# A change to a kernel

A Trainium2 kernel in Tile for eight cores. Each change is traced through the code before it is run; then its result is given, and at the end why.

## The inputs

From the reference program:

~~~python
D_MODEL = 1024
BATCH = 1
SEQ = 1024
DEPTH = 1
GRID_W = 64
CTX_LEN = 256
D_MIX = D_MODEL
HG_WIDTH = D_MIX // 2
HG_HEAD_DIM = 128
HG_HEADS = HG_WIDTH // HG_HEAD_DIM
HG_EXPAND = 128
HG_KDIM = HG_HEADS * HG_EXPAND
POOL_WIDTH = D_MIX - HG_WIDTH
POOL_WINDOWS = (2, 4, 8, 16)
POOL_GROUP = POOL_WIDTH // len(POOL_WINDOWS)
IN_COLS = 2 * HG_KDIM + HG_KDIM + 2 * HG_WIDTH + POOL_WIDTH
CHUNK = 64
N_EXPERTS = 32
TOP_K = 4
D_FF = D_MODEL
SWIGLU_LIMIT = 7.0
SWIGLU_ALPHA = 1.702
MOE_BLOCK = 128
EPS = 1e-6
kernel_name = "hybrid_hgrn2_pool_moe_dit_block"
_drawn_inputs = setup_float32
def setup_float32(seed: int = 0) -> dict:
    key = jax.random.key(0)
    ks = jax.random.split(key, 26)
    L, D, E, F = DEPTH, D_MODEL, N_EXPERTS, D_FF
    nrm = lambda k, s, sc: jax.random.normal(k, s, jnp.float32) * sc
    return {
        "x": nrm(ks[0], (BATCH, SEQ, D), 1.0),
        "c": nrm(ks[1], (BATCH, D), 1.0),
        "ctx": nrm(ks[2], (BATCH, CTX_LEN, D), 1.0),
        "c_ctx": nrm(ks[3], (D,), 1.0),
        "w_ada": nrm(ks[4], (L, D, 6 * D), 0.5 / math.sqrt(D)),
        "b_ada": nrm(ks[5], (L, 6 * D), 0.02),
        "g_pre_mix": 1.0 + nrm(ks[6], (L, D), 0.02),
        "g_post_mix": 1.0 + nrm(ks[7], (L, D), 0.02),
        "g_pre_ffn": 1.0 + nrm(ks[8], (L, D), 0.02),
        "g_post_ffn": 1.0 + nrm(ks[9], (L, D), 0.02),
        "w_in": nrm(ks[10], (L, D, IN_COLS), 1.0 / math.sqrt(D)),
        "w_out": nrm(ks[11], (L, D_MIX, D), 1.0 / math.sqrt(D_MIX)),
        "hgrn_lb_logits": nrm(ks[12], (L + 1, 2, HG_KDIM), 0.1),
        "hgrn_norm": 1.0 + nrm(ks[13], (L, HG_WIDTH), 0.02),
        "pool_w": nrm(ks[14], (L, len(POOL_WINDOWS), POOL_GROUP, POOL_GROUP), 1.0 / math.sqrt(POOL_GROUP)),
        "pool_scale": 1.0 + nrm(ks[15], (L, POOL_WIDTH), 0.1),
        "w_router": nrm(ks[16], (L, D, E), 1.0 / math.sqrt(D)),
        "b_router": nrm(ks[17], (L, E), 0.01),
        "w_gate": nrm(ks[18], (L, E, D, F), 1.0 / math.sqrt(D)),
        "b_gate": nrm(ks[19], (L, E, F), 0.01),
        "w_up": nrm(ks[20], (L, E, D, F), 1.0 / math.sqrt(D)),
        "b_up": nrm(ks[21], (L, E, F), 0.01),
        "w_down": nrm(ks[22], (L, E, F, D), 1.0 / math.sqrt(F)),
        "b_down": nrm(ks[23], (L, E, D), 0.01),
    }
def setup_float32(seed=0):
    import zlib
    import numpy as np
    out = dict(_drawn_inputs(seed))
    spreads = {}
    factors = {'ctx': 6.955,
     'c_ctx': 8.0,
     'g_pre_mix': 3.838,
     'g_post_mix': 3.349,
     'g_post_ffn': 8.0,
     'hgrn_lb_logits': 8.0,
     'hgrn_norm': 5.713,
     'b_router': 3.001,
     'b_gate': 8.0,
     'b_up': 8.0,
     'b_down': 8.0}
    for name, (base, spread) in spreads.items():
        noise = np.random.default_rng([zlib.crc32(name.encode()), seed]).standard_normal(out[name].shape)
        drawn = base * np.exp(spread * noise) if base else spread * noise
        out[name] = __import__('jax').numpy.asarray(drawn.astype(out[name].dtype))
    for name, factor in factors.items():
        out[name] = (out[name] * factor).astype(out[name].dtype)
    return out
def setup_inputs():
    return {k: jnp.asarray(v).astype(jnp.bfloat16) for k, v in setup_float32(0).items()}
~~~

## The kernel

This version passes the check below. Parts that the changes do not touch are left out, as marked.

~~~python
import numpy as np
import concourse.bass as bass
from concourse import mybir
F32 = mybir.dt.float32
F16 = mybir.dt.float16
BF = mybir.dt.bfloat16
I32 = mybir.dt.int32
ACT = mybir.ActivationFunctionType
OP = mybir.AluOpType
ALL8 = ("core_a", "core_b", "hbm")
GROUPS = [list(range(8))]
ds = bass.ds
# ... lines 13 to 26 stand in the diff
        def win(n, i):
            lo, hi = max(0, min(n, i - w // 2)), max(0, min(n, i - w // 2 + w))
            return lo, hi
        for p in range(128):
            c = 63 - p % 64
            for c2 in range(64):
# ... lines 33 to 42 left out
def mixer(tc, ins, nc, P, dbg):
    pid = nc.partition_id()
    dirv = pid // 4
    head = pid % 4
    keep = P["keep"]
    V, S, G, T = nc.vector, nc.scalar, nc.gpsimd, nc.tensor
    A = P["mixa"]
    hpg = tc.sbuf_pool(name="hp", bufs=1, side="right")
    HP = hpg.__enter__()
    with tc.sbuf_pool(name="mixx", bufs=1, side="right") as X:
        ij = keep.tile([128, 256], F32, name="ij")
        G.memset(ij[:], 1.0)
        G.affine_select(ij[:, 0:128], ij[:, 0:128], pattern=[[1, 128]], compare_op=OP.is_equal, fill=0.0, base=0, channel_multiplier=-1)
        G.affine_select(ij[:, 128:256], ij[:, 128:256], pattern=[[1, 128]], compare_op=OP.is_equal, fill=0.0, base=-127, channel_multiplier=1)
        ij16 = keep.tile([128, 256], F16, name="ij16")
        V.tensor_copy(ij16[:], ij[:])
        idb = keep.tile([128, 128], BF, name="idb")
        V.tensor_copy(idb[:], ij[:, 0:128])
        negj = A.tile([128, 128], F16, name="negj")
        V.tensor_scalar(negj[:], ij[:, 128:256], -1.0, None, op0=OP.mult)
        nhalf = keep.tile([128, 16], F32, name="nhalf")
# ... lines 64 to 69 left out
        att = A.tile([128, 8, 128], F16, name="att")
        G.memset(att[:], 0.0)
        va = X.tile([32, 128], BF, name="va")
        vb = X.tile([32, 128], BF, name="vb")
        G.memset(vb[:], 0.0)
        nc.scalar.dma_start(out=va[0:8, :], in_=ins["c"][0, :].rearrange("(a b) -> a b", b=128))
        nc.scalar.dma_start(out=va[8:16, :], in_=ins["c_ctx"][:].rearrange("(a b) -> a b", b=128))
        nc.scalar.dma_start(out=va[16:24, :], in_=ins["g_pre_mix"][0, :].rearrange("(a b) -> a b", b=128))
        nc.scalar.dma_start(out=va[24:26, :], in_=ins["b_ada"][0, ds(pid * 256, 256)].rearrange("(a b) -> a b", b=128))
        nc.scalar.dma_start(out=va[26:30, :], in_=ins["b_ada"][0, ds(pid * 512 + 2048, 512)].rearrange("(a b) -> a b", b=128))
        nc.scalar.dma_start(out=va[30:32, :], in_=ins["hgrn_lb_logits"][:, ds(dirv, 1), ds(head * 128, 128)].rearrange("l o k -> (l o) k"))
        wa1 = X.tile([128, 8, 256], BF, name="wa1")
        nc.sync.dma_start(out=wa1[:], in_=ins["w_ada"][0, :, ds(pid * 256, 256)].rearrange("(k p) c -> p k c", p=128))
        xt = []
        for b in range(10):
            t = X.tile([128, 1024], BF, name="xt", bufs=10)
            if b < 2:
                nc.sync.dma_start(out=t[:], in_=ins["ctx"][0, ds((dirv * (1 - 2 * b) + b) * 128, 128), :])
            else:
                c = b - 2
                nc.sync.dma_start(out=t[:], in_=ins["x"][0, ds((dirv * (7 - 2 * c) + c) * 128, 128), :])
            xt.append(t)
        win = HP.tile([128, 8, 512], BF, name="win")
        for i, col in enumerate((head * 128 + dirv * 512 + 512, head * 128, head * 128 + 1536, head * 128 + dirv * 512 + 2048)):
            nc.sync.dma_start(out=win[:, :, i * 128:(i + 1) * 128], in_=ins["w_in"][0, :, ds(col, 128)].rearrange("(k p) c -> p k c", p=128))
        nc.scalar.dma_start(out=vb[0:8, :], in_=ins["g_post_mix"][0, :].rearrange("(a b) -> a b", b=128))
        nc.scalar.dma_start(out=vb[8:16, :], in_=ins["g_pre_ffn"][0, :].rearrange("(a b) -> a b", b=128))
        nc.scalar.dma_start(out=vb[16:24, :], in_=ins["g_post_ffn"][0, :].rearrange("(a b) -> a b", b=128))
        nc.scalar.dma_start(out=vb[24:28, :], in_=ins["hgrn_norm"][0, :].rearrange("(a b) -> a b", b=128))
        nc.scalar.dma_start(out=vb[28:29, :], in_=ins["pool_scale"][:, ds(head * 128, 128)])
        tabs = nc.inline_tensor(pool_tables(), name="pool_tables")
        tab = A.tile([128, 192], F32, name="tab")
        nc.scalar.dma_start(out=tab[:], in_=tabs[ds(head, 1), :, :].rearrange("o p c -> (o p) c"))
        wpool = A.tile([128, 128], BF, name="wpool")
# ... lines 104 to 112 stand in the diff
        with tc.psum_pool(name="psA", bufs=2) as ps:
            pv = ps.tile([128, 64], BF, name="pv", bufs=1)
            T.transpose(pv[:, 0:32], va[:], idb[0:32, 0:32])
            V.tensor_copy(colv[:], pv[:, 0:32])
            sg0 = X.tile([128, 16], F32, name="sg0")
            S.activation(sg0[:], colv[:, 0:16], ACT.Sigmoid)
            sc = X.tile([128, 16], F16, name="sc")
            V.tensor_tensor(sc[:], colv[:, 0:16], sg0[:], op=OP.mult)
            scv = sc[:].rearrange("p (j k) -> p k j", j=2)
            pm = ps.tile([128, 16], F32, name="pm", bufs=1)
            for j in range(2):
                for k in range(8):
                    T.matmul(pm[:, 2 * j:2 * j + 2], wa1[:, k, j * 128:(j + 1) * 128], scv[:, k, :], start=(k == 0), stop=(k == 7))
            mine1 = X.tile([128, 4], F32, name="mine1")
            for j in range(2):
                V.tensor_scalar(mine1[:, 2 * j:2 * j + 2], pm[:, 2 * j:2 * j + 2], colv[:, 24 + j:25 + j], None, op0=OP.add)
            mod1 = A.tile([128, 8, 4], F32, name="mod1")
            with tc.collective(replica_groups=GROUPS, shared_outs=[mod1[:]], sems=1) as cc:
                (recv,) = cc.sems
                n = cc.remote_dma_broadcast_einops(mod1[:], mine1[:], remote_sem=recv, repeat="R p f -> S p R f")
                cc.wait_inc(recv, n, acquire=[mod1[:]])
            m1v = mod1[:].rearrange("p r (j s) -> p s (r j)", s=2)
            scl = A.tile([128, 2, 8], F32, name="scl")
            for s in range(2):
                V.scalar_tensor_tensor(scl[:, s, :], m1v[:, s, 8:16], 1.0, colv[:, 16:24], op0=OP.add, op1=OP.mult)
            shv = A.tile([128, 2, 8], F32, name="shv")
            V.tensor_copy(shv[:], m1v[:, :, 0:8])
            ss = X.tile([128, 10], F32, name="ss")
            rst = X.tile([128, 10], F32, name="rst")
            pss = []
            for b in range(10):
                if b % 2 == 0:
                    junk = X.tile([128, 1024], BF, name="junka", bufs=1)
                    S.activation(junk[:], xt[b][:], ACT.Square, accum_out=ss[:, b:b + 1])
# ... lines 147 to 149 left out
            for lo, hi in ((0, 2), (2, 6), (6, 10)):
# ... lines 151 to 158 left out
                for k in range(8):
                    pt = ps.tile([128, 512], F32, name="pt", bufs=4)
                    for i, b in enumerate(range(lo, hi)):
                        T.matmul(pt[:, i * 128:(i + 1) * 128], xt[b][:, k * 128:(k + 1) * 128], pss[b][:], start=True, stop=True)
                    o = hT[:, k, lo * 128:hi * 128]
                    if k % 2 == 0:
                        S.activation(o, pt[:, 0:w], ACT.Identity, bias=shv[:, src, k:k + 1], scale=scl[:, src, k:k + 1])
                    else:
                        V.tensor_scalar(o, pt[:, 0:w], scl[:, src, k:k + 1], shv[:, src, k:k + 1], op0=OP.mult, op1=OP.add)
            pv2 = ps.tile([128, 64], BF, name="pv", bufs=1)
            T.transpose(pv2[:, 0:32], vb[0:32, :], idb[0:32, 0:32])
            V.tensor_copy(colb[:], pv2[:, 0:32])
            lb = A.tile([128, 4], F32, name="lb")
            V.tensor_tensor(lb[:, 3:4], colv[:, 30:31], colv[:, 31:32], op=OP.subtract)
            S.activation(lb[:, 0:1], lb[:, 3:4], ACT.Sigmoid)
            V.tensor_scalar(lb[:, 1:2], lb[:, 0:1], -1.0, 1.0, op0=OP.mult, op1=OP.add)
            V.tensor_scalar(lb[:, 2:3], lb[:, 1:2], -1.0, None, op0=OP.mult)
            pm2 = ps.tile([128, 16], F32, name="pm", bufs=1)
            for j in range(4):
                for k in range(8):
                    T.matmul(pm2[:, j:j + 1], wa2[:, k, j * 128:(j + 1) * 128], scv[:, k, 0:1], start=(k == 0), stop=(k == 7))
            mine2 = X.tile([128, 4], F32, name="mine2")
            V.tensor_tensor(mine2[:], pm2[:, 0:4], colv[:, 26:30], op=OP.add)
            mod2 = X.tile([128, 8, 4], F32, name="mod2")
            with tc.collective(replica_groups=GROUPS, shared_outs=[mod2[:]], sems=1) as cc:
                (recv,) = cc.sems
                n = cc.remote_dma_broadcast_einops(mod2[:], mine2[:], remote_sem=recv, repeat="R p f -> S p R f")
                cc.wait_inc(recv, n, acquire=[mod2[:]])
            m2 = mod2[:].rearrange("p r j -> p (r j)")
            vec4 = X.tile([128, 32], F32, name="vec4")
            V.tensor_tensor(vec4[:, 0:8], m2[:, 0:8], colb[:, 0:8], op=OP.mult)
            V.scalar_tensor_tensor(vec4[:, 8:16], m2[:, 16:24], 1.0, colb[:, 8:16], op0=OP.add, op1=OP.mult)
            V.tensor_copy(vec4[:, 16:24], m2[:, 8:16])
# ... lines 192 to 203 stand in the diff
        Apool = BQ.tile([128, 8, 16, 64], F16, name="Apool")
        for j in range(8):
            G.tensor_tensor(Apool[:, j, :, :], tab[:, 0:64].unsqueeze(1).broadcast_to([128, 16, 64]),
                            tab[:, 64 + j * 16:64 + (j + 1) * 16].unsqueeze(2).broadcast_to([128, 16, 64]), op=OP.mult)
        sig = BP.tile([128, 1280], F32, name="sig")
        kk = BP.tile([128, 1280], F32, name="kk")
        bb = BP.tile([128, 1408], F32, name="bb")
        ones = BP.tile([128, 512], F32, name="ones")
        q32 = BP.tile([128, 1024], F32, name="q32")
        qsg = BQ.tile([128, 1024], F32, name="qsg")
# ... lines 214 to 220 stand in the diff
            for lo, hi in ((0, 256), (256, 768), (768, 1280)):
                w = hi - lo
                pf = ps.tile([128, 512], F32, name="pf")
                for k in range(8):
                    T.matmul(pf[:, 0:w], win[:, k, 0:128], hT[:, k, lo:hi], start=(k == 0), stop=(k == 7))
                S.activation(sig[:, lo:hi], pf[:, 0:w], ACT.Sigmoid)
            for i in range(2):
                pq = ps.tile([128, 512], F32, name="pf")
                for k in range(8):
                    T.matmul(pq[:], win[:, k, 128:256], hT[:, k, 256 + i * 512:768 + i * 512], start=(k == 0), stop=(k == 7))
                S.activation(qsg[:, i * 512:(i + 1) * 512], pq[:], ACT.Sigmoid)
                V.tensor_tensor(q32[:, i * 512:(i + 1) * 512], pq[:], qsg[:, i * 512:(i + 1) * 512], op=OP.mult)
            for b in range(10):
                w = 128 if b < 2 else 256
                pv = ps.tile([128, 256], F32, name="pvv", bufs=3)
                for k in range(8):
                    T.matmul(pv[:, 0:w], hT[:, k, b * 128:(b + 1) * 128], win[:, k, 256:256 + w], start=(k == 0), stop=(k == 7))
                V.tensor_copy(v16[:, b, :], pv[:, 0:128])
                if b >= 2:
                    S.activation(sendgz[:, b - 2, 0:128], pv[:, 128:256], ACT.Sigmoid)
                    S.copy(u16[:, b - 2, :], pv[:, 128:256])
            mT = BQ.tile([128, 1024], F16, name="mT")
            for hf in range(2):
                pp = ps.tile([128, 512], F32, name="pf")
                for j in range(8):
                    T.matmul(pp[:], u16[:, j, :], Apool[:, j, hf * 8:(hf + 1) * 8, :].rearrange("p r c -> p (r c)"), start=(j == 0), stop=False, skip_group_check=True)
                for nb in range(4):
                    j = 7 - (hf * 4 + nb)
                    T.matmul(pp[:, nb * 128:(nb + 1) * 128], u16[:, j, :], negj[:], start=False, stop=(nb == 3), skip_group_check=True)
                S.copy(mT[:, hf * 512:(hf + 1) * 512], pp[:])
                pz = ps.tile([128, 512], F32, name="pf")
                T.matmul(pz[:], wpool[:], mT[:, hf * 512:(hf + 1) * 512], start=True, stop=True)
                S.mul(sendgz[:, hf * 4:(hf + 1) * 4, 128:256], pz[:].rearrange("p (s t) -> p s t", t=128), colb[:, 28:29])
        with tc.collective(replica_groups=GROUPS, shared_outs=[recvgz[:]], sems=1) as cc:
            (recv,) = cc.sems
            n = cc.remote_dma_broadcast_einops(recvgz[:], sendgz[:], remote_sem=recv, rearrange="R p S f -> S p R f")
            cc.wait_inc(recv, n, acquire=[recvgz[:]])
# ... lines 258 to 260 left out
    wout = WO.tile([128, 8, 1024], BF, name="wout")
    for q in range(4):
        nc.sync.dma_start(out=wout[:, 2 * q:2 * q + 2, :], in_=ins["w_out"][0, q * 256:(q + 1) * 256, :].rearrange("(k p) c -> p k c", p=128))
    with tc.sbuf_pool(name="bg", bufs=1, reuse_waits="tile", side="right") as B:
        q16 = B.tile([128, 1024], F16, name="q16")
        k16 = B.tile([128, 1280], F16, name="k16")
        qin = B.tile([128, 1024], F16, name="qin")
        kout = B.tile([128, 1280], F16, name="kout")
        qd = B.tile([128, 1024], F32, name="qd")
# ... lines 270 to 276 stand in the diff
        pieces = ((0, 256), (256, 768), (768, 1280))
        for lo, hi in pieces:
            S.activation(bx[:, lo:hi], sig[:, lo:hi], ACT.Ln, bias=lb[:, 0:1], scale=lb[:, 1:2])
            V.tensor_scalar(kk[:, lo:hi], sig[:, lo:hi], lb[:, 2:3], lb[:, 1:2], op0=OP.mult, op1=OP.add)
            V.tensor_tensor_scan(bx[:, lo:hi], ones[:, 0:hi - lo], bx[:, lo:hi], bb[:, 127 + lo:128 + lo], op0=OP.mult, op1=OP.add)
        for lo, hi in pieces:
# ... lines 283 to 286 left out
            G.tensor_tensor(tq[:, 0:w].rearrange("p (c t) -> p c t", t=128), bch[:, :, 127:128].broadcast_to([128, n, 128]), bch, op=OP.subtract)
            te = B.tile([128, 512], F16, name="te", bufs=3)
            S.activation(te[:, 0:w], tq[:, 0:w], ACT.Exp)
# ... lines 290 to 292 left out
            V.tensor_tensor(td[:, 0:n].unsqueeze(2), bch[:, :, 127:128], b0, op=OP.subtract)
            S.activation(dec[:, lo // 128:hi // 128], td[:, 0:n], ACT.Exp)
# ... lines 295 to 297 left out
            G.tensor_copy(q16[:, xl:xh], q32[:, xl:xh])
            G.tensor_copy(k16[:, lo:hi], kk[:, lo:hi])
            tq = B.tile([128, 512], F32, name="tq", bufs=3)
            V.tensor_tensor(tq[:].rearrange("p (c t) -> p c t", t=128), bch, b0.broadcast_to([128, n, 128]), op=OP.subtract)
            te = B.tile([128, 512], F16, name="te", bufs=3)
            S.activation(te[:], tq[:], ACT.Exp)
            V.tensor_tensor(qin[:, xl:xh], q16[:, xl:xh], te[:], op=OP.mult)
            for l, h in enumerate((64, 32, 16)):
                nb = w // (2 * h)
                bl = bx[:, lo:hi].rearrange("p (n s t) -> p n s t", s=2, t=h)
                ref = bl[:, :, 0, h - 1:h].broadcast_to([128, nb, h])
# ... lines 309 to 329 left out
        with tc.psum_pool(name="psC", bufs=2) as ps:
            for g in ((0, 1), (2, 3, 4, 5), (6, 7, 8, 9)):
                pt = ps.tile([128, 512], F16, name="pkt", bufs=1)
# ... lines 333 to 364 left out
        with tc.collective(replica_groups=GROUPS, shared_outs=[recvo[:]], sems=1) as cc:
            (recv,) = cc.sems
            n = cc.remote_dma_broadcast_einops(recvo[:], sendo[:], remote_sem=recv, rearrange="R p S f -> S p R f")
            cc.wait_inc(recv, n, acquire=[recvo[:]])
# ... lines 369 to 376 left out
    x2 = keep.tile([128, 1024], F32, name="x2")
    with tc.sbuf_pool(name="mixo", bufs=1, reuse_waits="tile", side="right") as A, tc.psum_pool(name="psD", bufs=1) as ps:
        po = ps.tile([128, 512], F32, name="po")
        T.matmul(po[:], ij16[:, 0:128], recvo[:, 0:4, :].rearrange("p r f -> p (r f)"), start=True, stop=False)
        T.matmul(po[:], ij16[:, 128:256], recvo[:, 4:8, :].rearrange("p r f -> p (r f)"), start=False, stop=True)
        so = A.tile([128, 8], F32, name="so")
        junk = A.tile([128, 512], F32, name="junk")
        for h in range(4):
            S.activation(junk[:, h * 128:(h + 1) * 128], po[:, h * 128:(h + 1) * 128], ACT.Square, accum_out=so[:, h:h + 1])
        V.tensor_scalar(so[:, 0:4], so[:, 0:4], 1.0 / 128, 1e-6, op0=OP.mult, op1=OP.add)
        G.tensor_tensor(so[:, 4:8], so[:, 0:4], nhalf[:, 0:4], op=OP.pow)
        m = A.tile([128, 512], F16, name="m")
        for h in range(4):
            V.scalar_tensor_tensor(m[:, h * 128:(h + 1) * 128], po[:, h * 128:(h + 1) * 128], so[:, 4 + h:5 + h], recvgz[:, h, 0:128], op0=OP.mult, op1=OP.mult)
        pt = ps.tile([128, 512], F16, name="ptm")
        for h in range(4):
            T.transpose(pt[:, h * 128:(h + 1) * 128], m[:, h * 128:(h + 1) * 128], ij16[:, 0:128])
        mixT = A.tile([128, 4, 128], F16, name="mixT")
        for h in range(4):
            V.tensor_scalar(mixT[:, h, :], pt[:, h * 128:(h + 1) * 128], colb[:, 24 + h:25 + h], None, op0=OP.mult)
        py = ps.tile([128, 1024], F32, name="py")
        for n in range(2):
            for k in (4, 5, 6, 7, 0, 1, 2, 3):
                l = mixT[:, k, :] if k < 4 else recvgz[:, k, 128:256]
                T.matmul(py[:, n * 512:(n + 1) * 512], l, wout[:, k, n * 512:(n + 1) * 512], start=(k == 4), stop=(k == 3))
        st = A.tile([128, 8], F32, name="st")
        junk2 = A.tile([128, 1024], F32, name="junk2")
        for n in range(2):
            S.activation(junk2[:, n * 512:(n + 1) * 512], py[:, n * 512:(n + 1) * 512], ACT.Square, accum_out=st[:, n:n + 1])
        V.tensor_tensor(st[:, 2:3], st[:, 0:1], st[:, 1:2], op=OP.add)
        V.tensor_scalar(st[:, 2:3], st[:, 2:3], 1.0 / 1024, 1e-6, op0=OP.mult, op1=OP.add)
        G.tensor_tensor(st[:, 3:4], st[:, 2:3], nhalf[:, 0:1], op=OP.pow)
        t1 = A.tile([128, 1024], F32, name="t1")
        for n in range(2):
            sl = slice(n * 512, (n + 1) * 512)
            V.scalar_tensor_tensor(t1[:, sl], py[:, sl], st[:, 3:4], vbc[:, sl], op0=OP.mult, op1=OP.mult)
            V.tensor_tensor(x2[:, sl], t1[:, sl], xown[:, sl], op=OP.add)
            S.activation(junk2[:, sl], x2[:, sl], ACT.Square, accum_out=st[:, 4 + n:5 + n])
# ... lines 415 to 421 stand in the diff
            V.tensor_tensor(h2[:, sl], t1[:, sl], vbc[:, 2048 + n * 512:2560 + n * 512], op=OP.add)
        if dbg:
# ... lines 424 to 443 stand in the diff
            (recv,) = cc.sems
            n = cc.remote_dma_broadcast_einops(hg[:], h16[:], remote_sem=recv, repeat="R p f -> S (R p) f")
            cc.wait_inc(recv, n, acquire=[hg[:]])
        wr = M.tile([128, 8, 32], F32, name="wr")
        wrb = M.tile([128, 8, 32], BF, name="wrb")
        nc.scalar.dma_start(out=wrb[:], in_=ins["w_router"][0].rearrange("(k p) e -> p k e", p=128))
        G.tensor_copy(wr[:], wrb[:])
        brb = M.tile([1, 32], BF, name="brb")
        nc.scalar.dma_start(out=brb[:], in_=ins["b_router"][:, :])
        ones16 = M.tile([128, 128], F16, name="ones16")
# ... lines 454 to 474 stand in the diff
        lg = M.tile([128, 32], F32, name="lg")
        V.tensor_copy(lg[:], pl[:, 0:32])
        t8 = M.tile([128, 8], F32, name="t8")
        i8 = M.tile([128, 8], mybir.dt.uint32, name="i8")
# ... lines 479 to 494 stand in the diff
        V.scalar_tensor_tensor(gw[:], gw[:], nm[:, 2:3], sel[:], op0=OP.mult, op1=OP.add)
        gall = M.tile([128, 8, 32], F32, name="gall")
        with tc.collective(replica_groups=GROUPS, shared_outs=[gall[:]], sems=1, stream="g") as cc:
# ... lines 498 to 562 stand in the diff
                S.activation(sg[:], g[:], ACT.Sigmoid, scale=1.702)
                u = M.tile([128, 512], F16, name="u", bufs=2)
                V.tensor_scalar(u[:], pu[:].rearrange("p a b -> p (a b)"), 7.0, -7.0, op0=OP.min, op1=OP.max)
                ug = M.tile([128, 512], F16, name="ug", bufs=2)
# ... lines 567 to 585 stand in the diff
    with tc.sbuf_pool(name="fin", bufs=1, reuse_waits="tile", side="right") as F, tc.psum_pool(name="psF", bufs=1) as ps:
        ry = F.tile([128, 8, 1024], BF, name="ry")
        with tc.collective(replica_groups=GROUPS, shared_outs=[ry[:]], sems=1) as cc:
            (recv,) = cc.sems
            n = cc.remote_dma_broadcast_einops(ry[:], yd[0:1024, :], remote_sem=recv, rearrange="R (S p) f -> S p R f")
            cc.wait_inc(recv, n, acquire=[ry[:]])
        py = ps.tile([128, 1024], F32, name="py")
        for n in range(2):
            for r in range(8):
                T.matmul(py[:, n * 512:(n + 1) * 512], ij16[:, 0:128], ry[:, r, n * 512:(n + 1) * 512], start=(r == 0), stop=(r == 7))
        st = F.tile([128, 8], F32, name="st")
        junk = F.tile([128, 1024], F32, name="junk")
        for n in range(2):
            S.activation(junk[:, n * 512:(n + 1) * 512], py[:, n * 512:(n + 1) * 512], ACT.Square, accum_out=st[:, n:n + 1])
        V.tensor_tensor(st[:, 2:3], st[:, 0:1], st[:, 1:2], op=OP.add)
        V.tensor_scalar(st[:, 2:3], st[:, 2:3], 1.0 / 1024, 1e-6, op0=OP.mult, op1=OP.add)
        G.tensor_tensor(st[:, 3:4], st[:, 2:3], P["nhalf"][:, 0:1], op=OP.pow)
        t1 = F.tile([128, 1024], F32, name="t1")
# ... lines 604 to 610 stand in the diff
            (recv,) = cc.sems
            n = cc.remote_dma_broadcast_einops(fin[:], ob[:], remote_sem=recv, repeat="R p f -> S p R f")
            cc.wait_inc(recv, n, acquire=[fin[:]])
        nc.sync.dma_start(out=outs[0][0].rearrange("(r p) f -> p r f", p=128), in_=fin[:])
def kernel(tc, ins, outs, dbgset=None):
    nc = tc.nc
    dbg = None
    if dbgset is not None:
        def dbg(name, ap, shape, dt):
            t = nc.dram_tensor("dbg_" + name, shape, dt)
            dbgset.append("dbg_" + name)
            if len(ap.shape) == 3:
                ap = ap.rearrange("p a b -> p (a b)")
            nc.sync.dma_start(out=t[:, :], in_=ap)
    with tc.sbuf_pool(name="keep", bufs=1, side="left") as keep, tc.tile_pool(name="dram", bufs=1, space=bass.MemoryType.DRAM) as dram:
        P = {"keep": keep, "dram": dram}
        with tc.sbuf_pool(name="wts", bufs=NW, side="left") as wp, tc.sbuf_pool(name="late", bufs=1, side="left") as late:
# ... lines 628 to 646 stand in the diff
~~~

## The check

Each version is built for the chip and then run in the instruction-level simulator with its race detector on. The run must end, and the outputs must be finite and agree with the reference within bounds. A version can fail by a data race, a semaphore race, a deadlock, NaN or inf, wrong values, a read of memory that it has not written, or a refusal by the build. The simulator fills memory that was never written with NaN and refuses most reads of bytes that still belong to an earlier tile. Tile gives a tile its slot at its first write; tiles of one tag take their slots in the order in which the code first writes them, while other ready work may be reordered; a deadlock over slots is found when the kernel is built.

## Change 1, to the kernel above

~~~diff
--- before.py
+++ after.py
@@ -13,14 +13,7 @@
 NW = 5
 NW2 = 3
 def input_shard_spec():
-    return {
-        "w_gate": (None, ALL8, None, None),
-        "w_up": (None, ALL8, None, None),
-        "w_down": (None, ALL8, None, None),
-        "b_gate": (None, ALL8, None),
-        "b_up": (None, ALL8, None),
-        "b_down": (None, ALL8, None),
-    }
+    return {}
 def pool_tables():
     out = np.zeros((4, 128, 64 + 128), np.float32)
     for g, w in enumerate((2, 4, 8, 16)):
@@ -104,9 +97,9 @@
         nc.scalar.dma_start(out=wpool[:], in_=ins["pool_w"][0, ds(head, 1), :, :].rearrange("o p c -> (o p) c"))
         wa2 = X.tile([128, 8, 512], BF, name="wa2")
         nc.sync.dma_start(out=wa2[:], in_=ins["w_ada"][0, :, ds(pid * 512 + 2048, 512)].rearrange("(k p) c -> p k c", p=128))
-        xown = P["late"].tile([128, 1024], BF, name="xown")
+        xown = P["mixa"].tile([128, 1024], BF, name="xown")
         nc.sync.dma_start(out=xown[:], in_=ins["x"][0, ds(pid * 128, 128), :])
-        P["prefetch"]()
+        P["prefetch"](pid)
         hT = HP.tile([128, 8, 1280], F16, name="hT")
         colv = A.tile([128, 32], F32, name="colv")
         colb = keep.tile([128, 32], F32, name="colb")
@@ -192,12 +185,14 @@
             V.tensor_tensor(vec4[:, 24:32], m2[:, 24:32], colb[:, 16:24], op=OP.mult)
             pr = ps.tile([32, 128], F32, name="pv", bufs=1)
             T.transpose(pr[:], vec4[:], ij[:, 0:128])
-            rows = X.tile([32, 128], F16, name="rows")
+            rows = X.tile([32, 128], F32, name="rows")
             V.tensor_copy(rows[:], pr[:])
-            rdram = P["dram"].tile([32, 128], F16, name="rdram")
+            rdram = P["dram"].tile([32, 128], F32, name="rdram")
             nc.scalar.dma_start(out=rdram[:], in_=rows[:])
-            vbc = P["late"].tile([128, 4096], F16, name="vbc")
-            nc.scalar.dma_start(out=vbc[:], in_=rdram[:].rearrange("a b -> (a b)").unsqueeze(0).broadcast_to([128, 4096]))
+            vbc = A.tile([128, 3072], F32, name="vbc")
+            nc.scalar.dma_start(out=vbc[:], in_=rdram[0:24, :].rearrange("a b -> (a b)").unsqueeze(0).broadcast_to([128, 3072]))
+            v4 = P["late"].tile([128, 1024], F32, name="v4")
+            nc.scalar.dma_start(out=v4[:], in_=rdram[24:32, :].rearrange("a b -> (a b)").unsqueeze(0).broadcast_to([128, 1024]))
     bpg = tc.sbuf_pool(name="bp", bufs=1, reuse_waits="tile", side="left")
     BP = bpg.__enter__()
     with tc.sbuf_pool(name="bq", bufs=1, reuse_waits="tile", side="right") as BQ:
@@ -214,7 +209,7 @@
         v16 = BP.tile([128, 10, 128], F16, name="v16")
         u16 = BQ.tile([128, 8, 128], F16, name="u16")
         sendgz = BP.tile([128, 8, 256], F16, name="sendgz")
-        recvgz = P["late"].tile([128, 8, 256], F16, name="recvgz")
+        recvgz = P["mixa"].tile([128, 8, 256], F16, name="recvgz")
         G.memset(ones[:], 1.0)
         G.memset(bb[:, 127:128], 0.0)
         with tc.psum_pool(name="psB", bufs=2) as ps:
@@ -270,7 +265,7 @@
         kd = B.tile([128, 1024], F32, name="kd")
         lev = [B.tile([128, 1024], F16, name=f"lev{l}") for l in range(3)]
         sendo = B.tile([128, 8, 128], F16, name="sendo")
-        recvo = P["late"].tile([128, 8, 128], F16, name="recvo")
+        recvo = P["mixa"].tile([128, 8, 128], F16, name="recvo")
         dec = B.tile([128, 16], F32, name="dec")
         koT = B.tile([128, 10, 128], F16, name="koT")
         bx = bb[:, 128:1408]
@@ -415,7 +410,7 @@
         V.tensor_tensor(st[:, 6:7], st[:, 4:5], st[:, 5:6], op=OP.add)
         V.tensor_scalar(st[:, 6:7], st[:, 6:7], 1.0 / 1024, 1e-6, op0=OP.mult, op1=OP.add)
         G.tensor_tensor(st[:, 7:8], st[:, 6:7], nhalf[:, 0:1], op=OP.pow)
-        h2 = P["late"].tile([128, 1024], F32, name="h2")
+        h2 = P["keep"].tile([128, 1024], F32, name="h2")
         for n in range(2):
             sl = slice(n * 512, (n + 1) * 512)
             V.scalar_tensor_tensor(t1[:, sl], x2[:, sl], st[:, 7:8], vbc[:, 1024 + n * 512:1536 + n * 512], op0=OP.mult, op1=OP.mult)
@@ -424,20 +419,14 @@
             dbg("x2", x2[:], [128, 1024], F32)
             dbg("h2", h2[:], [128, 1024], F32)
     wog.__exit__(None, None, None)
-    P.update(pid=pid, x2=x2, h2=h2, vbc=vbc, ij=ij, ij16=ij16, idb=idb, nhalf=nhalf)
+    P.update(pid=pid, x2=x2, h2=h2, v4=v4, ij=ij, ij16=ij16, idb=idb, nhalf=nhalf)
 def moe(tc, ins, outs, nc, P, dbg):
     V, S, G, T = nc.vector, nc.scalar, nc.gpsimd, nc.tensor
     keep, late, dram = P["keep"], P["late"], P["dram"]
-    h2, x2, vbc, ij, ij16 = P["h2"], P["x2"], P["vbc"], P["ij"], P["ij16"]
-    pid, wt = P["pid"], P["wt"]
-    NB = 8
+    h2, x2, v4, ij, ij16 = P["h2"], P["x2"], P["v4"], P["ij"], P["ij16"]
+    pid, wt, yd = P["pid"], P["wt"], P["yd"]
     with tc.sbuf_pool(name="wts2", bufs=NW2, reuse_waits="tile", side="right") as w2p, tc.sbuf_pool(name="moe", bufs=1, reuse_waits="tile", side="right") as M, tc.psum_pool(name="psE", bufs=1) as ps:
-        P["load_rest"](w2p)
         hg = dram.tile([1024, 1024], F16, name="hg")
-        yd = dram.tile([1152, 1024], BF, name="yd")
-        zt = M.tile([128, 1024], BF, name="zt")
-        G.memset(zt[:], 0.0)
-        nc.scalar.dma_start(out=yd[:].rearrange("(a p) f -> p a f", p=128), in_=zt[:].unsqueeze(1).broadcast_to([128, 9, 1024]))
         h16 = M.tile([128, 1024], F16, name="h16")
         S.copy(h16[:], h2[:])
         with tc.collective(replica_groups=GROUPS, shared_outs=[hg[:]], sems=1, stream="h") as cc:
@@ -454,21 +443,35 @@
         G.memset(ones16[:], 1.0)
         upper = M.tile([128, 128], F16, name="upper")
         G.affine_select(upper[:], ones16[:], pattern=[[1, 128]], compare_op=OP.is_gt, fill=0.0, base=0, channel_multiplier=-1)
+        ind = M.tile([4, 512], F16, name="ind")
+        G.memset(ind[:], 1.0)
+        G.affine_select(ind[:], ind[:], pattern=[[1, 512]], compare_op=OP.is_ge, fill=0.0, base=0, channel_multiplier=-128)
+        G.affine_select(ind[:], ind[:], pattern=[[-1, 512]], compare_op=OP.is_ge, fill=0.0, base=127, channel_multiplier=128)
         iota1 = M.tile([128, 1024], F16, name="iota1")
         G.iota(iota1[:], pattern=[[1, 1024]], base=1, channel_multiplier=0, allow_small_or_imprecise_dtypes=True)
         iop = M.tile([128, 1], F32, name="iop")
         G.iota(iop[:], pattern=[[0, 1]], base=1024, channel_multiplier=1, allow_small_or_imprecise_dtypes=True)
+        io8 = M.tile([128, 8], F32, name="io8")
+        G.iota(io8[:], pattern=[[1, 8]], base=0, channel_multiplier=0, allow_small_or_imprecise_dtypes=True)
         seg = M.tile([128, 4, 8], F32, name="seg")
         G.memset(seg[:], 1.0)
         G.memset(seg[:, :, 0:1], 0.0)
+        vals = M.tile([128, 4, 8, 3], F16, name="vals")
+        G.iota(vals[:, :, :, 0:1], pattern=[[0, 4], [128, 8], [0, 1]], base=0, channel_multiplier=1, allow_small_or_imprecise_dtypes=True)
+        G.memset(vals[:, :, :, 1:2], 1.0)
+        iota0 = M.tile([128, 32], F32, name="iota0")
+        G.iota(iota0[:], pattern=[[1, 32]], base=0, channel_multiplier=0, allow_small_or_imprecise_dtypes=True)
         hr = M.tile([128, 8, 128], F32, name="hr")
-        pl = ps.tile([128, 64], F32, name="pl")
+        pl = ps.tile([128, 128], F32, name="pl")
         for hf in range(2):
             pt = ps.tile([128, 512], F32, name="mm", bufs=4)
             for i in range(4):
                 k = hf * 4 + i
                 T.transpose(pt[:, i * 128:(i + 1) * 128], h2[:, k * 128:(k + 1) * 128], ij[:, 0:128])
-            V.tensor_copy(hr[:, hf * 4:(hf + 1) * 4, :].rearrange("p a b -> p (a b)"), pt[:])
+            if hf == 0:
+                V.tensor_copy(hr[:, hf * 4:(hf + 1) * 4, :].rearrange("p a b -> p (a b)"), pt[:])
+            else:
+                S.copy(hr[:, hf * 4:(hf + 1) * 4, :].rearrange("p a b -> p (a b)"), pt[:])
         for k in range(8):
             T.matmul(pl[:, 0:32], hr[:, k, :], wr[:, k, :], start=(k == 0), stop=False)
         T.matmul(pl[:, 0:32], ones16[0:1, :], brb[:], start=False, stop=True)
@@ -479,16 +482,14 @@
         V.max_with_indices(t8[:], i8[:], lg[:])
         i8f = M.tile([128, 8], F32, name="i8f")
         V.tensor_copy(i8f[:], i8[:])
-        sel = M.tile([128, 32], F32, name="sel")
-        V.tensor_scalar(sel[:], iota1[:, 0:32], -1.0, i8f[:, 0:1], op0=OP.add, op1=OP.is_equal)
-        iota0 = M.tile([128, 32], F32, name="iota0")
-        V.tensor_scalar(iota0[:], iota1[:, 0:32], -1.0, None, op0=OP.add)
-        for j in range(1, 4):
-            V.scalar_tensor_tensor(sel[:], iota0[:], i8f[:, j:j + 1], sel[:], op0=OP.is_equal, op1=OP.add)
         nm = M.tile([128, 4], F32, name="nm")
         V.tensor_scalar(nm[:, 0:1], t8[:, 0:1], -1.0, None, op0=OP.mult)
         ex = M.tile([128, 32], F32, name="ex")
         S.activation(ex[:], lg[:], ACT.Exp, bias=nm[:, 0:1])
+        sel = M.tile([128, 32], F32, name="sel")
+        V.tensor_scalar(sel[:], iota0[:], i8f[:, 0:1], None, op0=OP.is_equal)
+        for j in range(1, 4):
+            V.scalar_tensor_tensor(sel[:], iota0[:], i8f[:, j:j + 1], sel[:], op0=OP.is_equal, op1=OP.add)
         gw = M.tile([128, 32], F32, name="gw")
         V.scalar_tensor_tensor(gw[:], ex[:], 1.0, sel[:], op0=OP.mult, op1=OP.mult, accum_out=nm[:, 1:2])
         V.reciprocal(nm[:, 2:3], nm[:, 1:2])
@@ -498,65 +499,95 @@
             (recv,) = cc.sems
             n = cc.remote_dma_broadcast_einops(gall[:], gw[:], remote_sem=recv, repeat="R p f -> S p R f")
             cc.wait_inc(recv, n, acquire=[gall[:]])
+        m32 = M.tile([128, 8, 32], F16, name="m32")
+        V.tensor_scalar(m32[:], gall[:], 0.5, None, op0=OP.is_gt)
+        for b in range(8):
+            T.matmul(pl[:, 64:96], ones16[:], m32[:, b, :], start=(b == 0), stop=(b == 7))
+        c32 = M.tile([128, 8, 4], F32, name="c32")
+        V.tensor_copy(c32[:].rearrange("p a b -> p (a b)"), pl[:, 64:96])
+        key = M.tile([128, 2, 8], F32, name="key")
+        V.tensor_reduce(key[:, 0, :], c32[:, :, 0:3], axis=mybir.AxisListType.X, op=OP.add)
+        V.scalar_tensor_tensor(key[:, 0, :], key[:, 0, :], 8.0, io8[:], op0=OP.mult, op1=OP.add)
+        V.scalar_tensor_tensor(key[:, 1, :].unsqueeze(2), c32[:, :, 3:4], 8.0, io8[:].unsqueeze(2), op0=OP.mult, op1=OP.add)
+        cmp = M.tile([128, 8, 8], F32, name="cmp")
+        V.tensor_tensor(cmp[:], key[:, 1, :].unsqueeze(1).broadcast_to([128, 8, 8]), key[:, 1, :].unsqueeze(2).broadcast_to([128, 8, 8]), op=OP.is_lt)
+        rk = M.tile([128, 32], F32, name="rk")
+        V.tensor_reduce(rk[:, 0:8], cmp[:], axis=mybir.AxisListType.X, op=OP.add)
+        mykey = M.tile([128, 1], F32, name="mykey")
+        V.tensor_copy(mykey[:], key[:, 0, ds(pid, 1)])
+        V.tensor_scalar(rk[:, 8:16], key[:, 0, :], mykey[:, 0:1], 0.0, op0=OP.is_gt, op1=OP.add, accum_out=rk[:, 16:17])
+        V.scalar_tensor_tensor(rk[:, 24:32], rk[:, 0:8], rk[:, 16:17], io8[:], op0=OP.is_equal, op1=OP.mult, accum_out=rk[:, 17:18])
+        dxi = M.tile([1, 1], I32, name="dxi")
+        V.tensor_scalar(dxi[:], rk[0:1, 17:18], 4.0, 3.0, op0=OP.mult, op1=OP.add)
+        dx = nc.values_load(dxi[0:1, 0:1], engines=[mybir.EngineType.SP, mybir.EngineType.Activation, mybir.EngineType.DVE], min_val=3, max_val=31)
         g4 = M.tile([128, 4, 8], F32, name="g4")
-        V.tensor_copy(g4[:], gall[:, :, ds(pid * 4, 4)].rearrange("p b e -> p e b"))
+        V.tensor_copy(g4[:, 0:3, :], gall[:, :, ds(pid * 4, 3)].rearrange("p b e -> p e b"))
+        V.tensor_copy(g4[:, 3:4, :], gall[:, :, ds(dx, 1)].rearrange("p b e -> p e b"))
         m4 = M.tile([128, 4, 8], F16, name="m4")
-        V.tensor_scalar(m4[:], g4[:], 0.5, None, op0=OP.is_gt)
         inc = M.tile([128, 4, 8], F32, name="inc")
-        V.tensor_tensor_scan(inc[:].rearrange("p e b -> p (e b)"), seg[:].rearrange("p e b -> p (e b)"), m4[:].rearrange("p e b -> p (e b)"), 0.0, op0=OP.mult, op1=OP.add)
         exc = M.tile([128, 4, 8], F16, name="exc")
-        V.tensor_tensor(exc[:], inc[:], m4[:], op=OP.subtract)
         lastc = M.tile([128, 4], F16, name="lastc")
-        V.tensor_copy(lastc[:].unsqueeze(2), inc[:, :, 7:8])
-        T.matmul(pl[:, 32:64], upper[:], m4[:].rearrange("p e b -> p (e b)"), start=True, stop=False)
-        T.matmul(pl[:, 32:64], ones16[:], exc[:].rearrange("p e b -> p (e b)"), start=False, stop=True)
         pos1 = M.tile([128, 4, 8], F32, name="pos1")
-        V.scalar_tensor_tensor(pos1[:].rearrange("p e b -> p (e b)"), pl[:, 32:64], 1.0, m4[:].rearrange("p e b -> p (e b)"), op0=OP.add, op1=OP.mult)
+        cnt = M.tile([1, 4], I32, name="cnt")
         pc = ps.tile([128, 16], F32, name="pc")
-        T.matmul(pc[:, 0:4], ones16[:], lastc[:], start=True, stop=True)
-        cnt = M.tile([1, 4], I32, name="cnt")
-        V.tensor_copy(cnt[:], pc[0:1, 0:4])
-        vals = M.tile([128, 4, 8, 3], F16, name="vals")
-        G.iota(vals[:, :, :, 0:1], pattern=[[0, 4], [128, 8], [0, 1]], base=0, channel_multiplier=1, allow_small_or_imprecise_dtypes=True)
-        G.memset(vals[:, :, :, 1:2], 1.0)
-        V.tensor_tensor(vals[:, :, :, 2:3], g4[:].unsqueeze(3), m4[:].unsqueeze(3), op=OP.subtract)
+        for a, b in ((0, 3), (3, 4)):
+            f = lambda t: t[:, a:b, :].rearrange("p e b -> p (e b)")
+            V.tensor_scalar(m4[:, a:b, :], g4[:, a:b, :], 0.5, None, op0=OP.is_gt)
+            V.tensor_tensor_scan(f(inc), f(seg), f(m4), 0.0, op0=OP.mult, op1=OP.add)
+            V.tensor_tensor(f(exc), f(inc), f(m4), op=OP.subtract)
+            V.tensor_copy(lastc[:, a:b].unsqueeze(2), inc[:, a:b, 7:8])
+            T.matmul(pl[:, 32 + 8 * a:32 + 8 * b], upper[:], f(m4), start=True, stop=False)
+            T.matmul(pl[:, 32 + 8 * a:32 + 8 * b], ones16[:], f(exc), start=False, stop=True)
+            V.scalar_tensor_tensor(f(pos1), pl[:, 32 + 8 * a:32 + 8 * b], 1.0, f(m4), op0=OP.add, op1=OP.mult)
+            T.matmul(pc[:, a:b], ones16[:], lastc[:, a:b], start=True, stop=True)
+            V.tensor_copy(cnt[:, a:b], pc[0:1, a:b])
+            V.tensor_tensor(vals[:, a:b, :, 2:3], g4[:, a:b, :].unsqueeze(3), m4[:, a:b, :].unsqueeze(3), op=OP.subtract)
         bias = []
         for e in range(4):
-            bt = M.tile([1, 3, 1024], BF, name="bgu", bufs=2)
-            for i, nme in enumerate(("b_gate", "b_up", "b_down")):
-                nc.scalar.dma_start(out=bt[:, i, :], in_=ins[nme][:, e, :])
-            bias.append(bt)
-        def block(e, sb):
-            wg, wu, wd = wt(e)
+            bgu = M.tile([4, 2, 2, 128], BF, name="bgu", bufs=2)
+            bd = M.tile([1, 1024], BF, name="bd", bufs=2)
+            ei = dx if e == 3 else pid * 4 + e
+            for i, nme in enumerate(("b_gate", "b_up")):
+                nc.scalar.dma_start(out=bgu[:, i, :, :], in_=ins[nme][:, ds(ei, 1), :].rearrange("a b (h i f) -> i (a b h) f", h=2, i=4))
+            nc.scalar.dma_start(out=bd[:], in_=ins["b_down"][:, ds(ei, 1), :].rearrange("a b f -> a (b f)"))
+            bias.append((bgu, bd))
+        nvs = [nc.values_load(cnt[0:1, e:e + 1], min_val=0, max_val=1024) for e in range(4)]
+        P["load_rest"](w2p, dx)
+        def prep(e, sb, nb=4):
             pc = ps.tile([128, 16], F32, name="pc")
             for b in range(8):
                 oh = M.tile([128, 128], F16, name="oh", bufs=3)
                 V.tensor_scalar(oh[:], iota1[:, sb * 128:(sb + 1) * 128], pos1[:, e, b:b + 1], None, op0=OP.is_equal)
                 T.matmul(pc[:, 0:3], oh[:], vals[:, e, b, :], start=(b == 0), stop=(b == 7))
-            sl = M.tile([128, 8], F32, name="sl", bufs=2)
+            sl = M.tile([128, 8], F32, name="sl", bufs=nb)
             V.tensor_copy(sl[:, 0:3], pc[:, 0:3])
             V.tensor_scalar(sl[:, 3:4], sl[:, 1:2], -1.0, 1.0, op0=OP.mult, op1=OP.add)
             V.scalar_tensor_tensor(sl[:, 4:5], sl[:, 3:4], iop[:, 0:1], sl[:, 0:1], op0=OP.mult, op1=OP.add)
-            ix = M.tile([128, 1], I32, name="ix", bufs=2)
+            ix = M.tile([128, 1], I32, name="ix", bufs=nb)
             V.tensor_copy(ix[:], sl[:, 4:5])
-            xg = M.tile([128, 1024], F16, name="xg", bufs=2)
+            xg = M.tile([128, 1024], F16, name="xg", bufs=3)
             G.memset(xg[:], 0.0)
             G.indirect_dma_start(out=xg[:], out_offset=None, in_=hg[:], in_offset=bass.IndirectOffsetOnAxis(ap=ix[:, 0:1], axis=0), bounds_check=1023, oob_is_err=False)
-            pt = ps.tile([128, 1024], F16, name="pxt", bufs=1)
+            pt = ps.tile([128, 1024], F16, name="pxt", bufs=2)
             for k in range(8):
                 T.transpose(pt[:, k * 128:(k + 1) * 128], xg[:, k * 128:(k + 1) * 128], ij16[:, 0:128])
-            xgT = M.tile([128, 8, 128], F16, name="xgT", bufs=2)
+            xgT = M.tile([128, 8, 128], F16, name="xgT", bufs=nb)
             V.tensor_copy(xgT[:].rearrange("p a b -> p (a b)"), pt[:])
+            return sl, ix, xgT
+        def compute(e, pr):
+            sl, ix, xgT = pr
+            wg, wu, wd = wt(e)
+            bgu, bd = bias[e]
             hT = M.tile([128, 8, 128], F16, name="hTe", bufs=2)
             for hf in range(2):
                 pg = ps.tile([128, 4, 128], F32, name="mm", bufs=4)
                 pu = ps.tile([128, 4, 128], F32, name="mm", bufs=4)
                 for pp, w, bi in ((pg, wg, 0), (pu, wu, 1)):
+                    T.matmul(pp[:].rearrange("p a b -> p (a b)"), bgu[:, bi, hf, :], ind[:], start=True, stop=False, skip_group_check=True)
                     for i in range(4):
                         f = hf * 4 + i
                         for k in range(8):
-                            T.matmul(pp[:, i, :], w[:, k, f * 128:(f + 1) * 128], xgT[:, k, :], start=(k == 0), stop=False)
-                        T.matmul(pp[:, i, :], bias[e][:, bi, f * 128:(f + 1) * 128], ones16[0:1, :], start=False, stop=True)
+                            T.matmul(pp[:, i, :], w[:, k, f * 128:(f + 1) * 128], xgT[:, k, :], start=False, stop=(i == 3 and k == 7), skip_group_check=True)
                 g = M.tile([128, 512], F32, name="g", bufs=2)
                 V.tensor_scalar(g[:], pg[:].rearrange("p a b -> p (a b)"), 7.0, None, op0=OP.min)
                 sg = M.tile([128, 512], F16, name="sg", bufs=2)
@@ -567,19 +598,25 @@
                 V.scalar_tensor_tensor(ug[:], u[:], 1.0, g[:], op0=OP.add, op1=OP.mult)
                 V.tensor_tensor(hT[:, hf * 4:(hf + 1) * 4, :].rearrange("p a b -> p (a b)"), ug[:], sg[:], op=OP.mult)
             y = M.tile([128, 1024], BF, name="y", bufs=2)
+            pd = [ps.tile([128, 512], F32, name="mm", bufs=4) for n in range(2)]
             for n in range(2):
-                pd = ps.tile([128, 512], F32, name="mm", bufs=4)
-                for k in range(8):
-                    T.matmul(pd[:], hT[:, k, :], wd[:, k, n * 512:(n + 1) * 512], start=(k == 0), stop=False)
-                T.matmul(pd[:], ones16[0:1, :], bias[e][:, 2, n * 512:(n + 1) * 512], start=False, stop=True)
-                S.mul(y[:, n * 512:(n + 1) * 512], pd[:], sl[:, 2:3])
+                T.matmul(pd[n][:], ones16[0:1, :], bd[:, n * 512:(n + 1) * 512], start=True, stop=False)
+            for kh in range(2):
+                for n in range(2):
+                    for k in range(kh * 4, kh * 4 + 4):
+                        T.matmul(pd[n][:], hT[:, k, :], wd[:, k, n * 512:(n + 1) * 512], start=False, stop=(k == 7))
+            for n in range(2):
+                S.mul(y[:, n * 512:(n + 1) * 512], pd[n][:], sl[:, 2:3])
             G.indirect_dma_start(out=yd[:], out_offset=bass.IndirectOffsetOnAxis(ap=ix[:, 0:1], axis=0), in_=y[:], in_offset=None, bounds_check=1151, oob_is_err=True, compute_op=OP.add)
+        pr = [prep(0, 0), prep(0, 1)]
         for e in range(4):
-            block(e, 0)
-            nv = nc.values_load(cnt[0:1, e:e + 1], min_val=0, max_val=1024)
+            p0, p1 = pr
+            if e < 3:
+                pr = [prep(e + 1, 0), prep(e + 1, 1)]
+            compute(e, p0)
             def rest(sb):
-                with tc.If(nv > 128 * sb):
-                    block(e, sb)
+                with tc.If(nvs[e] > 128 * sb):
+                    compute(e, p1 if sb == 1 else prep(e, sb, 4))
                     if sb < 7:
                         rest(sb + 1)
             rest(1)
@@ -604,7 +641,7 @@
         ob = F.tile([128, 1024], BF, name="ob")
         for n in range(2):
             sl = slice(n * 512, (n + 1) * 512)
-            V.scalar_tensor_tensor(t1[:, sl], py[:, sl], st[:, 3:4], vbc[:, 3072 + n * 512:3584 + n * 512], op0=OP.mult, op1=OP.mult)
+            V.scalar_tensor_tensor(t1[:, sl], py[:, sl], st[:, 3:4], v4[:, sl], op0=OP.mult, op1=OP.mult)
             V.tensor_tensor(ob[:, sl], t1[:, sl], x2[:, sl], op=OP.add)
         fin = F.tile([128, 8, 1024], BF, name="fin")
         with tc.collective(replica_groups=GROUPS, shared_outs=[fin[:]], sems=1) as cc:
@@ -628,19 +665,32 @@
             P["late"] = late
             names = [(e, n) for e in range(4) for n in ("w_gate", "w_up", "w_down")]
             tiles = {}
-            def load(i, pool):
+            chain = []
+            sync = mybir.DependencyInfo(mybir.DependencyClass.Sync, mybir.DependencyReason.DATA)
+            def load(i, pool, pid, dx=None):
                 e, nme = names[i]
                 t = pool.tile([128, 8, 1024], BF, name="w")
-                for q in range(4):
-                    nc.sync.dma_start(out=t[:, 2 * q:2 * q + 2, :], in_=ins[nme][0, e, q * 256:(q + 1) * 256, :].rearrange("(k p) f -> p k f", p=128))
+                ei = dx if e == 3 else pid * 4 + e
+                for q in range(8):
+                    d = nc.sync.dma_start(out=t[:, q, :], in_=ins[nme][0, ds(ei, 1), q * 128:(q + 1) * 128, :].rearrange("o p f -> (o p) f"))
+                    if len(chain) >= 3:
+                        tc.add_manual_dep(d.ins, chain[-3].ins.name, sync, reason="few loads in flight")
+                    chain.append(d)
                 tiles[i] = t
-            def load_rest(w2p):
+            def load_rest(w2p, dx):
                 for i in range(NW, 12):
-                    load(i, w2p if i < NW + NW2 else wp)
+                    load(i, w2p if i < NW + NW2 else wp, P["pid"], dx)
+            def prefetch(pid):
+                P["yd"] = dram.tile([1152, 1024], BF, name="yd")
+                zt = P["mixa"].tile([128, 1024], BF, name="zt")
+                nc.gpsimd.memset(zt[:], 0.0)
+                nc.sync.dma_start(out=P["yd"][:].rearrange("(a p) f -> p a f", p=128), in_=zt[:].unsqueeze(1).broadcast_to([128, 9, 1024]))
+                for i in range(NW):
+                    load(i, wp, pid)
             P["wt"] = lambda e: [tiles[3 * e + j] for j in range(3)]
             P["load_rest"] = load_rest
+            P["prefetch"] = prefetch
             with tc.sbuf_pool(name="mixa", bufs=1, side="left") as mixa:
                 P["mixa"] = mixa
-                P["prefetch"] = lambda: [load(i, wp) for i in range(NW)]
                 mixer(tc, ins, nc, P, dbg)
             moe(tc, ins, outs, nc, P, dbg)
~~~

### Trace

1. The hunks in order.
 - Shard spec: becomes `{}`, so `w_*` and `b_*` arrive with 32 experts.
 - Prefetch: `xown` goes from pool late to mixa, and `prefetch` takes `pid`.
 - `rows` and `rdram` become F32. `vbc` is [128, 3072] F32 in mixa, and `v4` is new in late.
 - `recvgz` and `recvo` move to mixa, `h2` to keep.
 - `moe` head: `yd` and its zero fill move to `prefetch`, and `load_rest` moves later.
 - Constants: `ind`, `io8`, `vals` and `iota0` move or are added; `pl` is 128 columns wide.
 - Routing: `m32`, `c32`, `key`, `rk`, `dx`; the position code is split into experts 0–2 and 3.
 - Biases: `bgu` [4,2,2,128] and `bd`. Blocks split into `prep` (tags sl, ix, xgT with 4 slots, xg 3, pxt 2) and `compute`.
 - `load`: eight DMAs per tile, chained by manual dependencies.

2. Indexing of full weights. `ei = dx if e == 3 else pid * 4 + e`, with `ds(ei, 1)`, gives [1,128,1024], flattened to 128 rows. `t[:, q, :]` receives rows q*128+p, the same layout as `(k p) f -> p k f`. For pid=7, e=2 the index is 30; dx is at most 31. All are inside 32.

3. Is `dx` a permutation that all cores agree on? `m32` marks selected tokens, since line 495 adds `sel` to the weight, giving values above 1 or 0. Eight matmuls with `ones16` put each expert's count on every partition. `c32` is [8 cores, 4], matching expert = 4*core + j.
 `key[:, 0]` is 8*(sum of three)+core and `key[:, 1]` is 8*fourth+core, all distinct and exact in F32. `cmp[i, k]` is key1[k] < key1[i], so `rk[:, 0:8]` is the ascending rank. `rk[:, 16:17]` counts cores with larger key0. The product with `io8`, summed, gives the core whose fourth expert has that rank. Both ranks run 0..7 without ties, so the map is one to one. `dxi` = 4j+3 lies in 3..31.

4. Who may read `dx`? The load lists SP, Activation and DVE. The users are the weight DMAs on sync, the bias DMAs on scalar and `gall[:, :, ds(dx, 1)]` on vector. All three are covered. `dxi` is written before the load.

5. Split position code. First trip a=0, b=3: `pl[:, 32:56]` gets `upper` with start and `ones16` with stop. Second trip: `pl[:, 56:64]`. The Trainium skill's PSUM page says that a start clears the written-bits of the whole bank but not the data. Could the second start land between the two matmuls of the first group? Its `m4[:, 3:4]` needs `g4[:, 3:4]`, which needs the register load of `dx`, and its DVE work follows the first trip's `exc` in code order. That alone makes the interleaving improbable, and Tile forbids it: it serializes a same-bank pair of two engines within a tile, here the read for `pos1` and the second start, and keeps two TensorE instructions there in queue order. The count group at 64:96 is finished before, because its copy into `c32` reads the same bank of `pl` and precedes in code order.
 `seg` is zero at block 0 of each expert, so cutting the scan at expert 3 changes nothing. `cnt` gets columns 0:3, then 3:4.

6. New biases. Source column h*512+i*128+f lands at partition i, slot h. `ind` keeps t ≥ 128p, then t ≤ 128p+127, so row i is one on [128i, 128i+127]. The K=4 matmul therefore writes bias (hf*4+i)*128+f into column block i. It carries start over all 512 columns; the 32 following matmuls have `start=False` and add. BF against F16 operands involves two 2-byte types with matching K. Down bias: `pd[n]` starts with `bd`, then k=0..3 and 4..7 follow for each n, with stop at k=7. The two halves are separate tiles, hence separate banks, so alternating groups do not clear each other.

7. PSUM in `moe`: pl 1, mm 4, pc 1, pxt 2 (1024 F16 = 2048 bytes each). That is eight banks, exactly full.

8. Can slots deadlock? For sl, ix and xgT: prep(0,0), prep(0,1), prep(1,0) and prep(1,1) fill four. `compute(0, p0)` then frees one, and `compute(e, p1)` in the first If frees another. Inside the second If, `prep(0, 2, 4)` takes the first freed slot; at sb=3 the slot of sb=2 is free after its own compute. At e=1, prep(2,0) and prep(2,1) take the slots of expert 0's pair. At e=3 no next expert is prepared. xg frees after its transposes, pc after its copy.
 mm: pg, pu, pg, pu, then two pd, which reuse slots that the first half's DVE reads have released; `hT` does not need pd. No cycle.

9. Weights. Tiles 0–4 fill wts, 5–7 fill wts2, and 8–11 reuse wts. Tile 8 waits for tile 0, read only by expert 0; tiles 9 and 10 wait for expert 0, and 11 for tile 3 of expert 1. Expert 1 needs 3, 4, 5 and expert 2 needs 6, 7, 8. Does the chain add a backward edge? `add_manual_dep(d.ins, chain[-3].ins.name, ...)` ties each load to one three earlier in the same order, which needs nothing later. `load_rest` now stands after `dx`, whose producers use no weights. bgu and bd for expert 2 wait on compute(0), which does not wait on them.

10. Zeroing of `yd`: memset of `zt`, then a sync DMA over 1152 rows, well before the scatter-adds. `yd` is one tracked DRAM tile, so the adds are ordered behind it and behind each other. The DMA page of the Trainium skill warns about repeated scatter indices: empty slots use 1024+p (`iop`) and full ones distinct tokens, so each is unique.

11. Moved tiles. `vbc` reads reach 2048+1024 = 3072, its exact width. `v4` takes rows 24:32, where `vec4[:, 24:32]` sits, and late stays open through the final block. `recvgz`, `recvo`, `xown` and `vbc` are last read in mixo, before mixa closes. `h2` in keep survives into `moe`.

12. Space, bytes per partition, in the bq phase, printed tiles only: keep 10176, wts 81920, late 4096, mixa 26272, hp 28672, bp 28672, bq 24576, total 204384. The Trainium skill gives about 208 KiB usable, leaving about 8,400. The bg phase, taking hp as closed in lines 258–260: 122464 + 28672 + wout 16384 + about 37440 = 204960. Lines 64 to 69 and 309 to 364 may hold further tiles; they are left out, so this closes only for what is printed. In `moe` roughly 200 KB stands, below the limit.

13. Names: `P["yd"]` is set in `prefetch`, `P["pid"]` before `load_rest`, and `NB` has no printed user left. `rest` and `f` are called inside the trip that defines them, so closures see the right `e`, `a` and `b`.

14. Weighing. No printed line yields a certain fault. Remaining doubt: unseen tiles in the 8 KiB of margin. The riskiest new access is the `dx`-indexed weight and bias load; `min_val=3, max_val=31` and the one-to-one rank map close it. The forecast is a pass.

Verdict before the run: it passes the check (chance of passing: 77 in 100).

### Result

The version deadlocked.

~~~text
concourse.bass_interp.DeadlockException: Deadlock detected!
Tile bgu_1321 (needed by I-1323, InstDMACopy from kernel.py::551) is waiting for a slot of tag 'bgu' (without tag= or offset=, a tile's tag is its name) of pool 'moe' (bufs=2); all of that tag's slots are held by bgu_1311, bgu_1316.
Tile w_1414 (needed by I-1415, InstDMACopy from kernel.py::675) is waiting for a slot of tag 'w' (without tag= or offset=, a tile's tag is its name) of pool 'wts' (bufs=5); all of that tag's slots are held by w_193, w_202, w_211, w_220, w_229.
Tile xgT_2047 (needed by I-1819, BassTileConditionalBlock from kernel.py::618) is waiting for a slot of tag 'xgT' (without tag= or offset=, a tile's tag is its name) of pool 'moe' (bufs=4); only 3 of that tag's slots are held (by xgT_1542, xgT_1589, xgT_1636), but this control-flow block can't start until as many are free as its body uses.
If the tiles on a line above must be live at the same time, raise bufs= for their tag or give some of them another tag.
Core 0, ins I-1324, InstDMACopy from kernel.py::551 deadlocked waiting for instruction I-1323, InstDMACopy from kernel.py::551 to start in instruction I-1324
Core 0, ins I-1325, InstDMACopy from kernel.py::552 deadlocked waiting for instruction I-1324, InstDMACopy from kernel.py::551 to start in instruction I-1325
Core 0, ins I-1328, InstDMACopy from kernel.py::551 deadlocked waiting for instruction I-1323, InstDMACopy from kernel.py::551 to start in instruction I-1328
Core 0, ins I-1328, InstDMACopy from kernel.py::551 deadlocked waiting for instruction I-1325, InstDMACopy from kernel.py::552 to start in instruction I-1328
Core 0, ins I-1330, InstDMACopy from kernel.py::552 deadlocked waiting for instruction I-1325, InstDMACopy from kernel.py::552 to start in instruction I-1330
Core 0, ins I-1330, InstDMACopy from kernel.py::552 deadlocked waiting for instruction I-1329, InstDMACopy from kernel.py::551 to start in instruction I-1330
[cut]
~~~

## Trying a fix

I-1819 is expert 0's outer `tc.If`, and xgT_2047 is the tile of `prep(0, 2, 4)` nested in it. The change runs `prep(1, 0)` and `prep(1, 1)` first. So xgT_1542 (p1, read in the block), xgT_1589 and xgT_1636 (expert 1) hold three of four slots; one is free. The body prepares sb 2 to 7 on the same tag and, as a unit, needs more slots free than that. The three are released only after it. bgu_1321 and w_1414 wait for expert 0's tiles, so for the same block. `sl` and `ix` have the same lifetimes and the same slip. The nested preps need slots that nothing live across the block holds: separate tags with 2 slots, the count used before the change. More slots on the shared tags would leave the body's demand competing with live tiles.

~~~diff
--- before.py
+++ after.py
@@ -554,5 +554,5 @@
         nvs = [nc.values_load(cnt[0:1, e:e + 1], min_val=0, max_val=1024) for e in range(4)]
         P["load_rest"](w2p, dx)
-        def prep(e, sb, nb=4):
+        def prep(e, sb, nb=4, r=""):
             pc = ps.tile([128, 16], F32, name="pc")
             for b in range(8):
@@ -560,9 +560,9 @@
                 V.tensor_scalar(oh[:], iota1[:, sb * 128:(sb + 1) * 128], pos1[:, e, b:b + 1], None, op0=OP.is_equal)
                 T.matmul(pc[:, 0:3], oh[:], vals[:, e, b, :], start=(b == 0), stop=(b == 7))
-            sl = M.tile([128, 8], F32, name="sl", bufs=nb)
+            sl = M.tile([128, 8], F32, name="sl" + r, bufs=nb)
             V.tensor_copy(sl[:, 0:3], pc[:, 0:3])
             V.tensor_scalar(sl[:, 3:4], sl[:, 1:2], -1.0, 1.0, op0=OP.mult, op1=OP.add)
             V.scalar_tensor_tensor(sl[:, 4:5], sl[:, 3:4], iop[:, 0:1], sl[:, 0:1], op0=OP.mult, op1=OP.add)
-            ix = M.tile([128, 1], I32, name="ix", bufs=nb)
+            ix = M.tile([128, 1], I32, name="ix" + r, bufs=nb)
             V.tensor_copy(ix[:], sl[:, 4:5])
             xg = M.tile([128, 1024], F16, name="xg", bufs=3)
@@ -572,5 +572,5 @@
             for k in range(8):
                 T.transpose(pt[:, k * 128:(k + 1) * 128], xg[:, k * 128:(k + 1) * 128], ij16[:, 0:128])
-            xgT = M.tile([128, 8, 128], F16, name="xgT", bufs=nb)
+            xgT = M.tile([128, 8, 128], F16, name="xgT" + r, bufs=nb)
             V.tensor_copy(xgT[:].rearrange("p a b -> p (a b)"), pt[:])
             return sl, ix, xgT
@@ -617,5 +617,5 @@
             def rest(sb):
                 with tc.If(nvs[e] > 128 * sb):
-                    compute(e, p1 if sb == 1 else prep(e, sb, 4))
+                    compute(e, p1 if sb == 1 else prep(e, sb, 2, "r"))
                     if sb < 7:
                         rest(sb + 1)
~~~

The blocks now take slr, ixr and xgTr, which are empty when a block starts; the four-slot tags serve only the outer preps, two experts' pairs at a time. The other tags in the body are released by work that waits for no block. The new tags add about 4.2 KB per partition to roughly 200.5 KB printed in moe, under about 208 KiB. A race or another fault hidden behind the deadlock is the main risk, so a pass is likely but not sure. Chance of passing: 72 in 100.

The patched version passed the check.

The pass confirms that taking `sl`, `ix` and `xgT` of the nested preps off the shared tags cures the fault; the patched version was not run on a chip. The bias loads stay as they were. It gives up only 4224 bytes per partition. Whether `sl` and `ix` needed the split was not tested. "released by work that waits for no block" is false later on: `compute(2, p0)` reads weight tile 8, which waits for expert 0's block. That block comes earlier and needs nothing of expert 2, so this wait closes no cycle.

## Why change 1 failed

The deciding rule here is in the message, as it puts it for `xgT`: this control-flow block can't start until as many of that tag's slots are free as its body uses. The exact demand is not printed. A slot whose last reader is inside the block cannot be freed in time to start it. Before the change, `block(e, 0)` finished with its tiles ahead of the If and nothing was prepared for the next expert, so both slots of each tag could be free.

On a chip. The build stops while the instructions are being ordered, so no program exists and nothing reaches a chip.

The trace in hindsight. Step 8 went wrong: "Inside the second If, `prep(0, 2, 4)` takes the first freed slot". It assumed that inside an If `compute(e, p1)` could release a slot midway. It never weighed what the body claims as a whole against what is still held at its start.

Step 9 erred likewise: "bgu and bd for expert 2 wait on compute(0), which does not wait on them" leaves out the If, which also reads expert 0's bias. That wait is no fault of its own: the patched version keeps it and passes. Step 14's "No printed line yields a certain fault" rests on step 8 and falls with it.

Step 5 asked about a written-bits interleaving in `pl`; the patched version keeps those lines and passes. The byte sums of step 12 hold on recount.

To carry over. When tiles are prefetched across a `tc.If`, take each tag that its nested body writes, count the slots still held when the block is to start, including tiles that only the block reads, and check that the free ones cover the slots that the nested body uses. That is not one slot per write: the patch's two-slot tag `xgTr` serves six nested writes. Tags written both outside and inside the block are where to look first.
